# A change to a kernel

A Trainium2 kernel in raw Bass. Each change is traced through the code before it is run; then its result is given, and at the end why.

## The inputs

From the reference program:

~~~python
D_MODEL = 1024
BATCH = 1
SEQ = 512
DEPTH = 1
DEC_BATCH = 8
DEC_SEQ = 1
PAST_LEN = 4096
PAGE_SIZE = 128
SB_HEADS = 8
SB_HEAD_DIM = 64
SB_WIDTH = SB_HEADS * SB_HEAD_DIM
SB_BLOCK = 128
SB_BIAS_HI = -2.0
SB_BIAS_LO = -10.0
GLA_HEADS = 4
GLA_DK = 64
GLA_DV = 128
GLA_KW = GLA_HEADS * GLA_DK
GLA_VW = GLA_HEADS * GLA_DV
GLA_GATE_RANK = 16
GLA_GATE_TAU = 16.0
GLA_CHUNK = 64
PEER_HEADS = 8
PEER_N_KEYS = 128
PEER_N_EXPERTS = PEER_N_KEYS * PEER_N_KEYS
PEER_TOPK = 16
PEER_QDIM = 256
PEER_HALF = PEER_QDIM // 2
PEER_BLOCK = 256
PLE_DIM = 256
RMS_EPS = 1e-6
_IN_SIZES = (SB_WIDTH, SB_WIDTH, SB_WIDTH,
             GLA_KW, GLA_KW, GLA_VW, GLA_VW,
             GLA_GATE_RANK,
             D_MODEL, D_MODEL)
IN_COLS = sum(_IN_SIZES)
_IN_SPLITS = tuple(int(s) for s in np.cumsum(_IN_SIZES)[:-1])
kernel_name = 'hybrid_stickbreak_gla_peer_step'
~~~

The reference program's inputs, by name, type and shape:

~~~text
x_prompt: float32 [1, 512, 1024]
x_sample: float32 [8, 1, 1024]
p_prompt: float32 [1, 1, 512, 256]
p_sample: float32 [1, 8, 1, 256]
cache_k: float32 [1, 320, 128, 8, 64]
cache_v: float32 [1, 320, 128, 8, 64]
state_gla: float32 [1, 8, 4, 64, 128]
page_table: int32 [8, 32]
norm1_g: float32 [1, 1024]
w_in: float32 [1, 1024, 5136]
b_gate: float32 [1, 2, 1024]
qa_norm_g: float32 [1, 64]
ka_norm_g: float32 [1, 64]
sb_bias: float32 [1, 8]
w_alpha: float32 [1, 16, 256]
b_alpha: float32 [1, 256]
ob_norm_g: float32 [1, 128]
w_up_a: float32 [1, 512, 1024]
w_up_b: float32 [1, 512, 1024]
w_o: float32 [1, 1024, 1024]
norm2_g: float32 [1, 1024]
w_peer_q: float32 [1, 1024, 2048]
peer_sub_keys: float32 [1, 8, 2, 128, 128]
expert_u: float32 [1, 16384, 1024]
expert_v: float32 [1, 16384, 1024]
norm3_g: float32 [1, 1024]
w_ple: float32 [1, 256, 1024]
w_ple_gate: float32 [1, 1024, 1024]
~~~

## The kernel

This version passes the check below. Parts that the changes do not touch are left out, as marked.

~~~python
from contextlib import ExitStack
import numpy as np
import concourse.bass as bass
from concourse import mybir
F32 = mybir.dt.float32
U32 = mybir.dt.uint32
I32 = mybir.dt.int32
ALU = mybir.AluOpType
ACT = mybir.ActivationFunctionType
AX = mybir.AxisListType
P = 128
D = 1024
KD = D // P
SEQ = 512
NB = 8
T = SEQ + NB
HALF = T // 2
HALVES = ((0, HALF), (HALF, T))
NT = SEQ // P
ROWS = [P] * NT + [NB]
PASS_COLS = ((0, 2 * P), (2 * P, T))
PASS_TILES = ((0, 1), (2, 3, NT))
H = 8
HD = 64
GH = 4
GDK, GDV = 64, 128
CHUNK = 64
NCH = SEQ // CHUNK
RANK = 16
TAU = 16.0
PAGES = 32
PAGE_ROW = H * HD
PAGE_COLS = 32
PH = 8
NKEYS = 128
TOPK = 16
SEL = PH * TOPK
PLE = 256
EPS = 1e-6
NEG = -1e30
LOWEST = -3.0e38
HP = P // 2
RING_K = 8
K_PAIRS = RING_K // 2
RING_V = 8
HALF_V = RING_V // 2
V_ROUNDS = PAGES // RING_V
V_EARLY = 5
V_FIRST = V_EARLY * PAGES
V_BANK = (7, 0, 0, 0, 2, 0, 2, 0)
V_NEXT = (False, True, True, True, True, True, False, False)
V_AFTER = {2: 2, 3: 3, 5: 4, 6: 5, 7: 6}
KEYS_BANK = (6, 1, 1, 1)
Z_BANKS = ((2, 3, 4), (5, 6, 7))
Y_BANK = 1
Z_PARTS = (((0, 0),), ((1, 0), (3, 384)), ((2, 0),))
Z_AT = {0: 0, 1: 512, 3: 896, 2: 1024}
Z_COLS = 1280
FOLD_AT = {1: 1, 4: 2}
PAGES_BESIDE = {0: 2, 1: 1, 3: 0, 2: 1}
# ... lines 61 to 67 stand in the diff
V_IN_PQ = {0: (6, 2), 1: (6, 4), 2: (6, 6), 3: (7, 0), 4: (7, 2), 5: (7, 4), 6: (7, 6)}
FOLD_PQ = {1: 5, 5: 6, 8: 7}
FIRST_QUERIES, FIRST_LISTS = 10, 7
QUERIES_AT = ({-1: 9, 0: 10, 1: 11, 3: 12, 4: 13, 5: 14, 6: 15},
              {g: j for j, g in enumerate((49, 50, 51, 52, 55, 56, 57, 58, 61, 62, 63, 64, 67, 68, 69, 70))})
LISTS_AT = ({0: 7, 3: 8, 4: 9, 5: 10, 6: 11, 9: 12, 10: 13, 11: 14, 12: 15},
            {g + 3: j for g, j in QUERIES_AT[1].items()})
PAIRS_AT = {(0, 1): 1, (0, 2): 7, (0, 3): 13, (1, 0): 17, (1, 1): 23, (1, 2): 29, (1, 3): 35,
            (2, 0): 56, (2, 1): 62, (2, 2): 68, (2, 3): 74, (3, 0): 78, (3, 1): 82, (3, 2): 86, (3, 3): 90}
PASS_AT = 11
EMBED_AT = (76, 89, 102)
END_ORDER = (0, 1, 2, 4, 3)
SAMPLE_ROUND = 11
SAMPLES_AT = 92
SAMPLE_STEP = 2 * SAMPLE_ROUND
SAMPLE_LISTS_AT = 77
PAIR_SLOTS = 32
RING_W = 3
RING_G = 8
RING_S = 4
ROUNDS = SEL // RING_G
STEPS = 2 * ROUNDS
S_QA, S_KA, S_QB, S_KB, S_VA, S_VB, S_RB, S_GA, S_GB = 0, 4, 8, 10, 12, 16, 20, 24, 32
S_UP, S_WO, S_PQ, S_END = 40, 48, 56, 72
FRONT = (*range(S_QA, S_KA), *range(S_QB, S_VA), *range(S_VB, S_RB), *range(S_VA, S_VB), *range(S_KA, S_QB), *range(S_RB, S_GA))
FRONT_USES, PASS_USES, RB_USES = len(FRONT), 48, 4
RB_AT = 7
def rounds_of(t):
    return ROUNDS + 1 if t == NT - 1 else ROUNDS
def steps_of(t):
    return 2 * rounds_of(t)
def is_sample_round(t, i):
    return t == NT - 1 and i == SAMPLE_ROUND
def first_slot(t, i):
    return RING_G * (i - 1 if t == NT - 1 and i > SAMPLE_ROUND else i)
def pass_use(p):
    return FRONT_USES + (PASS_USES + RB_USES) * p
def rb_use(m):
    return FRONT_USES + PASS_USES + m
def gate_use(p, m, u):
    return pass_use(p) + 3 * m + u
def up_use(p, m):
    return pass_use(p) + 3 * m + 2
def wo_use(p, i):
    return pass_use(p) + 24 + i
def pq_use(p, j):
    return pass_use(p) + 32 + j
CONSTS = {}
def _consts():
    i, j = np.arange(P)[:, None], np.arange(P)[None, :]
    pieces = [
        ("ident", i == j),
        ("mean_head", (i // HD == j // HD) / float(HD)),
        ("neg_tri", -1.0 * (i >= j)),
        ("neg_mask", NEG * (i >= j)),
        ("keep_mask", i < j),
        ("gla_mask", (i <= j) & (i // CHUNK == j // CHUNK)),
        ("page_reset", np.broadcast_to(np.arange(512) % PAGES != 0, (P, 512))),
        ("ident64", i % HP == j[:, 0:HP]),
        ("iota16", np.broadcast_to(np.arange(TOPK), (P, TOPK))),
        ("sample_of", np.arange(P)[:, None] // (P // NB) == np.arange(NB)[None, :]),
        ("own_head", i[:, 0:1] % PAGE_COLS == np.arange(H)[None, :]),
        ("mean_model", np.full((P, 1), 1.0 / D)),
        ("mean_gdv", np.full((P, 1), 1.0 / GDV)),
        ("neg_one", np.full((P, 1), -1.0)),
        ("zero", np.zeros((P, 1))),
        ("eps", np.full((P, 1), EPS)),
        ("one", np.ones((P, 1))),
        ("chunk_reset", np.broadcast_to(np.arange(SEQ) % CHUNK != 0, (P, SEQ))),
    ]
    at = 0
    for name, a in pieces:
        CONSTS[name] = (at, at + a.shape[1])
        at += a.shape[1]
    return np.concatenate([np.asarray(a, np.float32) for _, a in pieces], axis=1)
N_CONST = _consts().shape[1] - SEQ
V_G1, V_QG, V_KG, V_BA, V_BG, V_OG, N_VEC = 0, 8, 9, 10, 12, 28, 29
class Steps:
    def __init__(self, eng, own):
        self.eng, self.own, self.count, self.last = eng, own, {}, None
# ... lines 148 to 165 left out
def build(nc, A):
    with ExitStack() as ctx:
# ... lines 168 to 1070 left out
        def _(dve):
# ... lines 1072 to 1090 left out
                gain = V_QG if j < 4 else V_KG
                dve.wait_ge(qkstd, 2 * (j + 1))
                std = qa_std[:, j] if j < 4 else ob_tmp[:, (j - 4) % 3]
                c.then(V.scalar_tensor_tensor, out=qk[:, j], in0=qk[:, j], scalar=vecs[:, gain:gain + 1], in1=std,
                       op0=ALU.mult, op1=ALU.mult, signal=qk_done)
            for j in range(4):
                head_norm(j)
            c.settle()
            dve.sem_inc(v_free, RING_V)
            dve.wait_ge(qb_landed, 32)
            z4 = zs.rearrange("p (b h g) -> p b g h", b=NB, h=H)
            multiplied = [0]
            def sum_heads(n):
                b, first = n // (PAGES // 2), PAGES - 2 - 2 * (n % (PAGES // 2))
                dve.wait_ge(k_mul, K_PAIRS + n + 1)
                V.tensor_reduce(z4[:, b:b + 1, first:first + 2, :].rearrange("p a c h -> p (a c) h"),
                                prod[:, 2 * (n % 2):2 * (n % 2) + 2].rearrange("p u (h d) -> p u h d", d=HD), AX.X, ALU.add).then_inc(k_sum, 1)
            def keys(count):
                for n in range(multiplied[0], multiplied[0] + count):
                    i, b = n % K_PAIRS, n // (PAGES // 2)
                    for s in (2 * i, 2 * i + 1):
                        dve.wait_ge(k_landed[s], 16 * (n // K_PAIRS + 1))
                    if n >= 2:
                        dve.wait_ge(k_sum, n - 1)
                    q = qbc[:, b:b + 1, :].to_broadcast([P, 2, PAGE_ROW])
                    V.tensor_tensor(prod[:, 2 * (n % 2):2 * (n % 2) + 2], kring[:, 2 * i:2 * i + 2], q, ALU.mult).then_inc(k_mul, 1)
                    if n % PAGES:
                        sum_heads(n - 1)
                    if n % PAGES == PAGES - 1:
                        sum_heads(n)
                multiplied[0] += count
            def two_samples(q):
                return zs[:, 512 * q:512 * q + 512]
            def scores_bias(q):
                dve.wait_ge(k_sum, PAGES * (q + 1))
                if q >= 1:
                    dve.wait_ge(dec_z, q)
                zb3 = two_samples(q).rearrange("p (b h g) -> p b h g", b=2, h=H)
                brow = bias_row.rearrange("p (b h g) -> p b h g", b=1, g=1).to_broadcast([P, 2, H, PAGES])
                c.also(V.tensor_tensor, zb3, zb3, brow, ALU.add)
                c.then(absolute, part_l, two_samples(q), signal=zb_ready)
            def scores_softplus(q):
                dve.wait_ge(dec_l, q + 1)
                c.also(V.scalar_tensor_tensor, out=part_l, in0=two_samples(q), scalar=0.0, in1=part_l, op0=ALU.max, op1=ALU.add)
                c.then(V.tensor_tensor_scan, part_sum, cst("page_reset"), part_l, 0.0, ALU.mult, ALU.add, signal=dec_sp)
            def scores_argument(q):
                dve.wait_ge(dec_z, q + 1)
                c.also(V.tensor_tensor, two_samples(q), two_samples(q), bank[KEYS_BANK[q]][:, :], ALU.add, signal=dec_arg)
            def own_heads(b):
                if b < V_EARLY:
                    dve.wait_ge(v_free, RING_V + (b + 1) * PAGES)
                else:
                    dve.wait_ge(v_wide_free, (b - V_EARLY + 1) * PAGES)
                if b >= 2:
                    dve.wait_ge(v_done, b - 1)
                own = cst("own_head").rearrange("p (h o) -> p h o", o=1).to_broadcast([P, H, HD])
                by_head = lambda x: x.rearrange("p (h d) -> p h d", d=HD)
                c.also(V.tensor_tensor, by_head(v_own[b % 2]), by_head(bank[V_BANK[b]][:, :]), own, ALU.mult, signal=v_masked)
            keys(9)
            dve.wait_ge(wab_landed, 96)
            laf = view("la")
            dve.wait_ge(proj_taken, VB_ITEM)
            c.then(absolute, la_tmp, laf, signal=la_in)
            keys(2)
            dve.wait_ge(gla_e, 1)
            dve.wait_ge(reset_landed, 16)
            c.also(V.scalar_tensor_tensor, out=laf, in0=laf, scalar=0.0, in1=la_tmp, op0=ALU.min, op1=ALU.subtract)
            c.settle()
            for m in range(2):
                c.also(V.tensor_tensor_scan, cum[:, m], chunk_reset, la[:, m, 0:SEQ], 0.0, ALU.mult, ALU.add)
            c.settle()
            chunks = lambda x: x.rearrange("p m (c i) -> p (m c) i", i=CHUNK)
            ch = chunks(cum)
            c.also(V.tensor_tensor, chunks(kt), ch, ch[:, :, CHUNK // 2 - 1:CHUNK // 2].to_broadcast([P, 2 * NCH, CHUNK]), ALU.subtract)
            c.also(V.tensor_tensor, chunks(kd), ch[:, :, CHUNK - 1:CHUNK].to_broadcast([P, 2 * NCH, CHUNK]), ch, ALU.subtract, signal=la_in)
            keys(4)
            dve.wait_ge(gla_e, 6)
            c.also(V.tensor_copy, chunk_decay, view("qe").rearrange("p (c i) -> p c i", i=CHUNK)[:, :, CHUNK - 1])
            c.also(V.tensor_tensor, kd, kd, qkb[:, 2:4, 0:SEQ], ALU.mult, signal=gla_in)
            c.also(V.tensor_tensor, qt, qt, qkb[:, 0:2, 0:SEQ], ALU.mult)
# ... lines 1171 to 1177 stand in the diff
                    dve.wait_ge(sc_ready, 2 * u + par + 1)
                    c.also(V.tensor_tensor, sc_v[:, par], bank[2 + par].rearrange("p (a c) -> p a c", a=4), mask4, ALU.mult, signal=sc_done)
            def gla_states(u):
                dve.wait_ge(u_ready, u + 1)
                for ch4 in range(4):
                    cc = 4 * u + ch4
                    c.settle()
                    for m in range(2):
                        ub = cc % 2
                        ucol = (ch4 // 2 * 2 + m) * P
                        c.also(V.scalar_tensor_tensor, out=states[:, cc + 1, m], in0=states[:, cc, m],
                               scalar=chunk_decay[:, m * NCH + cc:m * NCH + cc + 1], in1=bank[ub][:, ucol:ucol + P],
                               op0=ALU.mult, op1=ALU.add, signal=states_done if (cc in (3, 7) and m == 1) else None)
            def sample_state(b):
                dve.wait_ge(vb_ready, b + 1)
                for par in range(2):
                    rows = slice(64 * par, 64 * par + 64)
                    for m in range(2):
                        v_b = bank[b % 2][rows, (2 * m + par) * GDV:(2 * m + par + 1) * GDV]
                        last = V.scalar_tensor_tensor(out=sstate[rows, b, m], in0=v_b, scalar=qkb[rows, 2 + m, SEQ + b:SEQ + b + 1],
                                                      in1=sstate[rows, b, m], op0=ALU.mult, op1=ALU.add)
                last.then_inc(vb_taken, 1)
            gla_masks(0)
            keys(1)
            gla_states(0)
            keys(4)
            scores_bias(0)
            keys(1)
            scores_softplus(0)
            keys(1)
            gla_masks(1)
            scores_argument(0)
            keys(1)
            head_norm(4)
            gla_states(1)
            head_norm(5)
            keys(5)
            head_norm(6)
            dve.wait_ge(state_landed, 16)
            dec = sample_decay.rearrange("p m (b o) -> p b m o", o=1).to_broadcast([P, NB, 2, GDV])
            c.then(V.tensor_tensor, sstate, sstate, dec, ALU.mult)
            head_norm(7)
            sample_state(0)
            for b in range(1, NB):
                keys(1)
                sample_state(b)
            dve.wait_ge(vb_taken, NB)
            dve.sem_inc(ss_ready, 1)
            own_heads(0)
            keys(6)
            def ob_norm(h):
                dve.wait_ge(ob_std, 2 * (h + 1))
                (a, b), (a2, b2) = PASS_COLS
                c.also(V.scalar_tensor_tensor, out=srb[:, h, a:b], in0=ob[:, h, a:b], scalar=vecs[:, V_OG:V_OG + 1], in1=srb[:, h, a:b],
                       op0=ALU.mult, op1=ALU.mult)
                c.also(V.scalar_tensor_tensor, out=srb[:, h, a2:b2], in0=ob[:, h, a2:b2], scalar=vecs[:, V_OG:V_OG + 1],
                       in1=ob_tmp[:, h % 3, a2:b2], op0=ALU.mult, op1=ALU.mult)
                c.then(V.tensor_tensor, srb[:, h, a:b], srb[:, h, a:b], ob_tmp[:, h % 3, a:b], ALU.mult, signal=yb_ready)
            for h in range(GH):
                ob_norm(h)
                keys(2)
            keys(1)
            scores_bias(1)
            for h in range(H):
                at = 2 * Z_COLS * (h % 2)
                logits, soft = tmp[:, at:at + Z_COLS], tmp[:, at + Z_COLS:at + 2 * Z_COLS]
                keys(1)
                dve.wait_ge(att_l, 7 * (h + 1))
                c.also(V.tensor_tensor, soft, logits, soft, ALU.add, signal=att_sp)
                if h == 0:
                    scores_softplus(1)
                    keys(1)
                    scores_argument(1)
                elif h in FOLD_AT:
                    own_heads(FOLD_AT[h])
                keys(HEAD_KEYS[h] - (2 if h == 0 else 1))
            def mix_rows(p, m):
                a, b = PASS_COLS[p]
                dve.wait_ge(up_ready, 16 * p + 2 * m + 2)
                dve.wait_ge(gate_taken, gates_before(p) + 2 * m + 2)
                if p == 1 and m == 0:
                    dve.wait_ge(pq_ready, 16)
                gates = gtmp[:, m % 2, :, 0:b - a]
                c.also(V.tensor_tensor, gates[:, 0], gates[:, 0], bank[6][:, 0:b - a], ALU.mult, signal=up_taken)
                c.also(V.tensor_tensor, gates[:, 1], gates[:, 1], bank[7][:, 0:b - a], ALU.mult, signal=up_taken)
                c.then(V.tensor_tensor, mix[:, m, 0:b - a], gates[:, 0], gates[:, 1], ALU.add, signal=mix_ready)
            def add_rows(p, half):
                dve.wait_ge(rows_landed, 16 if p == 0 else 48)
                for n, t in enumerate(PASS_TILES[p]):
                    R = ROWS[t]
                    dve.wait_ge(wo_ready, 2 * half + n + 1 if p == 0 else 4 + 3 * half + n + 1)
                    hh = h1row(t)[0:R, 512 * half:512 * half + 512]
                    c.also(V.tensor_tensor, hh, hh, bank[wo_bank(p, half, n)][0:R, :], ALU.add, signal=wo_taken)
            def second_norm(p):
                dve.wait_ge(second_landed, 32)
                for t in PASS_TILES[p]:
                    R = ROWS[t]
                    dve.wait_ge(h_std, t + 1)
                    c.also(V.reciprocal, rstd2[0:R, t:t + 1], ssq[0:R, 5 + t:6 + t])
                    c.then(V.scalar_tensor_tensor, out=xn2row(t)[0:R], in0=h1row(t)[0:R], scalar=rstd2[0:R, t:t + 1], in1=g2[0:R],
                           op0=ALU.mult, op1=ALU.mult, signal=xn2_ready)
            def two_best(values, best, where, done=None):
                for part in range(2):
                    pick = slice(8 * part, 8 * part + 8)
                    c.settle()
                    for x, v, w in zip(values, best, where):
                        c.also(V.max, v[:, pick], x)
                    c.settle()
                    for n, (x, v, w) in enumerate(zip(values, best, where)):
                        c.also(V.max_index, w[:, pick], v[:, pick], x, signal=done if part and n == len(values) - 1 else None)
                    if part == 0:
                        c.settle()
                        for x, v, w in zip(values, best, where):
                            c.also(V.match_replace, x, v[:, pick], x, LOWEST)
            def key_lists(p, j):
                dve.wait_ge(s_taken, 16 * p + j + 1)
                tiles = PASS_TILES[p][0:2]
                two_best([s_ring[:, j % RING_S, n * P:n * P + P] for n in range(2)], [v16[t][:, j] for t in tiles],
                         [i16[t][:, j] for t in tiles], done=topk_done)
            FIRST_HALF, LAST_HALF, ALL = slice(0, PH // 2), slice(PH // 2, PH), slice(0, PH)
            def select_lists(t, heads):
                R = ROWS[t]
                s4 = v16[t][0:R].rearrange("p (h c) k -> p h c k", c=2)[:, heads]
                slots = slice(heads.start % 4, heads.start % 4 + heads.stop - heads.start)
                c4 = cand[0:R, slots].rearrange("p h (i j) -> p h i j", i=TOPK)
                wide = [R, heads.stop - heads.start, TOPK, TOPK]
                s1 = s4[:, :, 0].rearrange("p h (k o) -> p h k o", o=1).to_broadcast(wide)
                s2 = s4[:, :, 1].rearrange("p h (o k) -> p h o k", o=1).to_broadcast(wide)
                c.then(V.tensor_tensor, c4, s1, s2, ALU.add)
            def select_best(t, heads):
                R = ROWS[t]
                each = range(heads.start, heads.stop)
                two_best([cand[0:R, h % 4] for h in each], [top[0:R, 0, h] for h in each], [top_u[0:R, 2, h] for h in each])
            def select_places(t, heads, done):
                R = ROWS[t]
                c.settle()
                best = top[0:R, 0, heads, 0:1].to_broadcast([R, heads.stop - heads.start, TOPK])
                c.also(V.tensor_tensor, top[0:R, 1, heads], top[0:R, 0, heads], best, ALU.subtract, signal=done)
                c.also(V.tensor_scalar, top_u[0:R, 3, heads], top_u[0:R, 2, heads], 4, None, ALU.logical_shift_right)
                c.also(V.tensor_scalar, top_u[0:R, 4, heads], top_u[0:R, 2, heads], 15, None, ALU.bitwise_and)
                lists = slice(2 * heads.start, 2 * heads.stop)
                c.also(V.tensor_copy, i16f[0:R, lists], i16[t][0:R, lists])
                c.settle()
                for part in range(2):
                    c.also(V.tensor_copy, top[0:R, 5 + part, heads], top_u[0:R, 3 + part, heads])
# ... lines 1323 to 1367 left out
            for m in range(8):
                keys(GATE_KEYS[m])
# ... lines 1370 to 2110 left out
~~~

## The check

Each version is built for the chip and then run in the instruction-level simulator with its race detector on. The run must end, and the outputs must be finite and agree with the reference within bounds. A version can fail by a data race, a semaphore race, a deadlock, NaN or inf, wrong values, a read of memory that it has not written, or a refusal by the build. The simulator fills memory that was never written with NaN and refuses most reads of bytes that still belong to an earlier tile.

## Change 1, to the kernel above

~~~diff
--- before.py
+++ after.py
@@ -61,7 +61,7 @@
 V_IN_HEADS = (((1, 7),), ((2, 0), (2, 1), (2, 2)), ((2, 3), (2, 4)), ((2, 5), (2, 6), (2, 7)), ((3, 0), (3, 1)),
               ((3, 2), (3, 3)), ((3, 4), (3, 5)), ((3, 6), (3, 7)))
 HEAD_KEYS = (5, 5, 5, 5, 5, 5, 4, 4)
-GATE_KEYS = (4, 4, 3, 3, 3, 3, 3, 3)
+GATE_KEYS = (4, 4, 4, 4, 3, 3, 3, 3)
 V_IN_GATES = {4: (4, 0), 5: (4, 1), 6: (4, 2), 7: (4, 3)}
 V_IN_WO = {0: ((4, 4),), 1: ((4, 5), (5, 0)), 2: ((4, 6), (5, 1)), 3: ((4, 7), (5, 2)), 4: ((5, 3), (5, 4)),
            5: ((5, 5), (5, 6)), 6: ((5, 7), (6, 0)), 7: ((6, 1),)}
@@ -1171,7 +1171,7 @@
             c.also(V.tensor_tensor, kt, kt, qkb[:, 2:4, 0:SEQ], ALU.mult, signal=gla_in)
             c.then(V.tensor_tensor, qe, qe, qkb[:, 0:2, 0:SEQ], ALU.mult)
             c.also(V.memset, states[:, 0], 0.0, signal=gla_in)
-            keys(14)
+            keys(12)
             mask4 = cst("gla_mask").rearrange("p (a c) -> p a c", a=1).to_broadcast([P, 4, P])
             def gla_masks(u):
                 for par in range(2):
~~~

### Trace

1. Hunk 1 changes `GATE_KEYS` from (4,4,3,3,3,3,3,3), sum 26, to (4,4,4,4,3,3,3,3), sum 28. It sets how many key page pairs `keys(GATE_KEYS[m])` handles in the gate loop. Hunk 2 changes `keys(14)` to `keys(12)` after the `states` memset on the Vector queue. Touched: `kring`, `prod`, `zs`, and semaphores `k_landed`, `k_mul`, `k_sum`. No shape, bank or allocation changes.

2. Does the total still come out? Sample index is `b = n // (PAGES // 2)`, 16 pairs per sample, 8 samples, so 128 pairs are needed. Calls before the change: 9+2+4+14 = 29; then 1, 4, 1, 1, 1, 5 gives 42; `for b in range(1, NB)` adds 7 for 49; `keys(6)` gives 55; four `keys(2)` after `ob_norm` give 63; `keys(1)` gives 64. The heads add the sum of `HEAD_KEYS`, 38: head 0 makes 1+1+(5-2) = 5 and the others 1+(HEAD_KEYS[h]-1). That is 102, and the gates' 26 make 128. After the change, 126-26 = 100 before the gates, plus 28, is again 128. The total is preserved; only the middle is shifted two lower.

3. Ring and `prod` use inside `keys`. Each pair waits `k_landed[s]` at 16*(n // 4 + 1) and, for n >= 2, `k_sum` >= n-1. Those thresholds depend on n alone, so moving where n is handled leaves them consistent. First trip n=0: multiply into prod slots 0-1, no sum. n=1: multiply, then `sum_heads(0)`, which waits `k_mul` >= 5 (K_PAIRS 4 + 0 + 1). This is unaffected; the initial credit of `k_mul` is in lines left out, but it is the same for both versions.

4. What depends on the number of pairs issued? `scores_bias(q)` begins with `dve.wait_ge(k_sum, PAGES * (q + 1))`, on the very queue that issues the sums. `k_sum` is incremented in the printed code only by `sum_heads`, one per call. The sum runs one pair behind: `if n % PAGES: sum_heads(n - 1)`, and `if n % PAGES == PAGES - 1: sum_heads(n)` catches up at n=31, 63, 95, 127.

5. q = 0: the wait needs 32. Pairs issued beforehand, after the change: 9+2+4+12 = 27, `keys(1)` 28, `keys(4)` 32. The last is n=31, so `sum_heads(30)` and `sum_heads(31)` are both issued and `k_sum` reaches 32. Satisfied exactly. Before the change 34 pairs stood there. This first use stays good.

6. Between them: `keys(1)` 33, `keys(1)` 34, `keys(1)` 35, `keys(5)` 40, seven in the sample loop 47, `keys(6)` 53, four `keys(2)` 61, `keys(1)` 62. Then `scores_bias(1)`, which needs `k_sum` >= 64.

7. State there: the last pair issued is n=61. 61 % 32 = 29, so only `sum_heads(60)` follows it. Sums 0 to 60 have been issued, so `k_sum` tops out at 61. In the passing version 64 pairs stood there, the last n=63, both trailing sums issued, `k_sum` = 64: the margin was zero. The cut of two puts it three short.

8. Can anything else supply the three? Pairs 62 and 63 come from `keys(1)` and `keys(1)` in head h=0, which sit behind `scores_bias(1)` in the same Vector program. The wait stands first in that program, so the Vector queue never reaches them. Could another engine increment `k_sum`? The threshold `k_sum, n - 1` for reuse of `prod` slots would be wrong if it counted anything but these sums, and the exact 32 per q fits only this producer. Other engines' programs are left out, but the printed protocol makes the Vector engine the producer. The vector program therefore waits on its own later increment.

9. Remaining places. The gate loop with 4,4,4,4,3,3,3,3 would start from 100 and end at 128; the later `scores_bias(2)` and `(3)` calls lie in lines left out and cannot be checked, but are never reached. The `gla_masks(0)` section uses `bank[2 + par]`, and `sample_state` uses `bank[b % 2]`; none depends on the pair count. No new operand or memory access appears, so no build refusal over operands arises.

10. Weighing: the total balances and the first threshold is met exactly, but the second needs 64 sums with only 61 issued ahead of it on the same queue. This happens on every schedule, before any wrong value could be seen. The forecast is a Vector queue stuck at `scores_bias(1)`, with other engines waiting behind it.

Verdict before the run: it deadlocks (chance of passing: 3 in 100).

### Result

The version deadlocked.

~~~text
DeadlockException: Deadlock detected!
simulate(): machine quiescent with 40 timeline(s) still parked — deadlock:
  Core 0: DVE waits for an instruction of its own.
  Core 0: DVE is stuck at I-10306 (EventSemaphore, just before kernel.py:152): k_sum (Sem154) is 61 and must be >= 64. DVE I-10315 (TensorReduce, kernel.py:1106) would add 1, but comes 5 instructions after this wait, on the same engine; 66 more instructions would ad
~~~

## Trying a fix

Step 7 found it: k_sum (Sem154) is 61 and must be >= 64 at scores_bias(1), since keys(12) left 62 pairs there. The repair must put two pairs before that wait and take two from the last heads, keeping 28 for the gates and 128 in all.

~~~diff
--- before.py
+++ after.py
@@ -61,5 +61,5 @@
 V_IN_HEADS = (((1, 7),), ((2, 0), (2, 1), (2, 2)), ((2, 3), (2, 4)), ((2, 5), (2, 6), (2, 7)), ((3, 0), (3, 1)),
               ((3, 2), (3, 3)), ((3, 4), (3, 5)), ((3, 6), (3, 7)))
-HEAD_KEYS = (5, 5, 5, 5, 5, 5, 4, 4)
+HEAD_KEYS = (5, 5, 5, 5, 5, 5, 3, 3)
 GATE_KEYS = (4, 4, 4, 4, 3, 3, 3, 3)
 V_IN_GATES = {4: (4, 0), 5: (4, 1), 6: (4, 2), 7: (4, 3)}
@@ -1237,5 +1237,5 @@
                 ob_norm(h)
                 keys(2)
-            keys(1)
+            keys(3)
             scores_bias(1)
             for h in range(H):
~~~

With keys(3), 64 pairs precede scores_bias(1), and n = 63 issues both trailing sums, so k_sum can reach 64. The heads then add 36 and the gates 28, again 128. The first bias still stands at exactly 32. The risk lies in left-out lines: a loader or a later bias may rely on 102 pairs before the gates, where 100 now stand. If scores_bias(2) follows the heads, its 96 is met, so passing is likely. Chance of passing: 85 in 100.

The patched version passed the check.

The run confirms the patched version ends with outputs within bounds in the simulator; it was not run on a chip. The patch cures the fault: 64 pairs stand before the second bias. It keeps 28 pairs for the gates, but the two that the gates gained now come, in effect, from heads 6 and 7. "must put two pairs ... and take two from the last heads" is too strong: two pairs from other calls after the wait balance the total too.

## Why change 1 failed

The deciding rule comes from the code: a wait must not precede, in its own program, the only increments that can meet it. `keys(14)` had protected the place, because the pairs before `scores_bias(1)` then ended where `keys` catches up its late sum. The Trainium skill's page on debugging hangs lists unsatisfiable semaphore waits as a cause, so a chip would hang too (not run).

The trace in hindsight. The forecast was right. Steps 6 and 7 decided it, and they hold.

Step 8 inferred that no other engine raises `k_sum`, since those programs are left out. The message bears it out: it says that DVE waits for an instruction of its own, names one Vector add and counts 66 more (their engine is not in the printed part). With the 61 these make 128, exactly the number of `sum_heads` calls.

Steps 3 and 9 left open the starting credit of `k_mul` and the later `scores_bias` calls, both in lines left out. The failing run showed that `k_mul` let 61 sums through, but nothing of the later calls. The patched version ran to its end with 100 pairs before the gates, so whatever waits the left-out lines hold were met with that count.

To carry over. When work is moved between calls that feed a counting semaphore on one in-order queue, recount the increments issued before every wait on it, not only the total. Include any one-behind lag and the places where it catches up.
